# A change to a kernel

A Trainium2 kernel in raw Bass. Each change is traced through the code before it is run; then its result is given, and at the end why.

## The inputs

From the reference program:

~~~python
D_MODEL = 1024
BATCH = 1
SEQ = 256
DEPTH = 1
D_MIX = D_MODEL
RWKV_WIDTH = D_MIX // 2
RWKV_HEAD_DIM = 64
RWKV_HEADS = RWKV_WIDTH // RWKV_HEAD_DIM
DECAY_LORA = 64
ICLR_LORA = 64
GATE_LORA = 128
GLA_V_WIDTH = D_MIX - RWKV_WIDTH
GLA_HEADS = 4
GLA_DV = GLA_V_WIDTH // GLA_HEADS
GLA_DK = GLA_DV // 2
GLA_K_WIDTH = GLA_HEADS * GLA_DK
GLA_GATE_LORA = 16
GLA_TAU = 16.0
GLA_CHUNK = 16
N_GROUPS = 4
EXPERTS_PER_GROUP = 8
N_EXPERTS = N_GROUPS * EXPERTS_PER_GROUP
TOP_K = 2
D_EXPERT = 512
MOE_BLOCK = 128
RMS_EPS = 1e-6
RWKV_GN_EPS = 64e-5
RWKV_SPLITS = (RWKV_WIDTH, RWKV_WIDTH, RWKV_WIDTH, DECAY_LORA, DECAY_LORA, ICLR_LORA, ICLR_LORA, GATE_LORA)
GLA_SPLITS = (GLA_K_WIDTH, GLA_K_WIDTH, GLA_V_WIDTH, GLA_GATE_LORA, GLA_GATE_LORA, GLA_V_WIDTH)
RWKV_COLS = sum(RWKV_SPLITS)
D_IN_PROJ = RWKV_COLS + sum(GLA_SPLITS)
DEPTH_2 = 2
N_EVEN = (DEPTH_2 + 1) // 2
N_ODD = DEPTH_2 // 2
Q_BLOCK = 128
EPS = 1e-6
SB_HEADS = 8
SB_HEAD_DIM = 64
MLA_HEADS = 8
def setup_inputs(seed=0):
    out = dict(first_inputs(seed))
    for name, value in second_inputs(seed + 1).items():
        if name != "x":
            out[name + "_2"] = value
    return out
def setup_inputs(seed=0):
    import zlib
    import numpy as np
    out = dict(_drawn_inputs(seed))
    spreads = {}
    factors = {'rw_ln_b': 4.122,
     'moe_b_coarse': 3.5,
     'moe_b_fine': 3.016,
     'att_q_latent_norm_2': 5.425,
     'att_kv_latent_norm_2': 3.754,
     'att_q_norm_2': 3.385,
     'att_k_norm_2': 4.162,
     'ssm_norm_2': 42.958,
     'ssm_a_re_2': 200.0,
     'dffn_norm_2': 5.68,
     'moe_norm_2': 4.348,
     'ssm_a_im_2': 2.9,
     'ssm_log_dt_2': 2.913,
     'ssm_b_re_2': 2.863,
     'ssm_b_im_2': 3.255,
     'ssm_c_re_2': 2.995,
     'ssm_c_im_2': 2.827}
    for name, (base, spread) in spreads.items():
        noise = np.random.default_rng([zlib.crc32(name.encode()), seed]).standard_normal(out[name].shape)
        drawn = base * np.exp(spread * noise) if base else spread * noise
        out[name] = jnp.asarray(drawn.astype(out[name].dtype))
    for name, factor in factors.items():
        out[name] = (out[name] * factor).astype(out[name].dtype)
    return out
~~~

## The kernel

This version passes the check below. Parts that the changes do not touch are left out, as marked.

~~~python
from contextlib import ExitStack
import numpy as np
import concourse.bass as bass
from concourse import mybir
F32 = mybir.dt.float32
ALU = mybir.AluOpType
ACT = mybir.ActivationFunctionType
AXX = mybir.AxisListType.X
P = 128
T = 256
TT = T // P
D = 1024
KT = D // P
# ... lines 14 to 33 left out
N_E1, F1 = 32, 512
N_E2, F2 = 8, 3584
FC = 512
NFC = F2 // FC
CAP = P
HALF = CAP // 2
QUART = CAP // 4
THIRDS = 3 * QUART
# ... lines 42 to 59 left out
def constants():
# ... lines 61 to 71 left out
    for l in range(1, NLEV + 1):
        b = 2 ** l
        lev.append((ri // b == ci // b) & (ri % b >= b // 2) & (ci % b < b // 2))
# ... lines 75 to 80 left out
    k["before"] = r < c
# ... lines 82 to 98 left out
class Ring:
    def __init__(self, banks, filled, emptied, stages):
        self.banks, self.filled, self.emptied = banks, filled, emptied
        self.at, n = {}, 0
        for name, count in stages:
# ... lines 104 to 112 left out
    def take(self, eng, n):
        eng.wait_ge(self.filled, n + 1)
        return self.bank(n)
    def landed(self, eng, n):
        eng.wait_ge(self.emptied, n + 1)
# ... lines 118 to 127 left out
def block_kernel(nc, a, out):
    ctx = ExitStack()
    with ctx:
        def sb(name, shape, dt=F32, stack=None):
            return (stack or ctx).enter_context(nc.sbuf_tensor(name, shape, dt))
# ... lines 133 to 139 left out
        hT = sb("hT", [P, KT, T])
# ... lines 141 to 149 left out
        def cst(name, i=0, n=None):
            o, m = C0[name]
            n = m if n is None else n
# ... lines 153 to 187 left out
        S = sb("S", [P, NCH, 4, HD], stack=rw)
# ... lines 189 to 208 left out
        flat0, flat2, flath = [x[:].rearrange("p a b -> p (a b)") for x in (slot[0], slot[2], hT)]
# ... lines 210 to 252 left out
        yT = hT[:, 0:4, :]
# ... lines 254 to 256 left out
        hcos = hT[:, 4:8, :].rearrange("p (m c) b -> p m c b", m=2)
# ... lines 258 to 261 left out
        ffn = ExitStack()
        sg = sb("sg", [P, 2, T], stack=ffn)
        hact = sb("hact", [P, 2, 4, T], stack=ffn)
        lg = sb("lg", [P, TT, 36], stack=ffn)
        lm = sb("lm", [P, TT, 32], stack=ffn)
        top = sb("top", [P, TT, 8], stack=ffn)
        wexp = sb("wexp", [P, TT, N_E1], stack=ffn)
        msk = sb("msk", [P, TT, N_E1], stack=ffn)
        rank = sb("rank", [P, TT, N_E1], stack=ffn)
        cnt = sb("cnt", [P, 3], stack=ffn)
        over = sb("over", [P, 1], mybir.dt.int32, stack=ffn)
        sel = sb("sel", [P, 2, TT, CAP], stack=ffn)
        selT = sb("selT", [CAP, T], stack=ffn)
        xgT = sb("xgT", [P, 2, KT, CAP], stack=ffn)
        sgx = sb("sgx", [CAP, FC], stack=ffn)
        hsb = sb("hsb", [CAP, FC], stack=ffn)
        hTs = sb("hTs", [P, 4, CAP], stack=ffn)
        yacc = sb("yacc", [CAP, D], stack=ffn)
        packed8 = ExitStack()
        xgh = sb("xgh", [P, 2, KT, HALF], stack=packed8)
        selh = sb("selh", [P, 2, TT, CAP], stack=packed8)
        selTh = sb("selTh", [CAP, T], stack=packed8)
        yacch = sb("yacch", [CAP, FC], stack=packed8)
        hTh = hTs[:, :, :].rearrange("p a b -> p (a b)")[:, 0:4 * HALF].rearrange("p (a b) -> p a b", a=4)
        rank_o = sb("rank_o", [P, TT, N_E2], stack=packed8)
        wexp_o = sb("wexp_o", [P, TT, N_E2], stack=packed8)
        cnt8 = sb("cnt8", [P, 4, N_E2], stack=packed8)
        hot = sb("hot", [P, 2, N_E2, N_E2], stack=packed8)
        lineup = sb("lineup", [P, N_E2], mybir.dt.int32, stack=packed8)
        packed8.close()
# ... lines 292 to 297 stand in the diff
        part = hact_[0:2 * QUART, 2 * FC:4 * FC].rearrange("p (a b) -> p a b", a=2)
        hq = sg[:, :, :].rearrange("p a b -> p (a b)")[0:QUART, :]
        ffn.close()
        first_in = sem("first_in")
        tables_in = sem("tables_in")
        rows_in = sem("rows_in")
        x_in = sem("x_in")
        lora_in = sem("lora_in")
        up_in = sem("up_in")
        ssm_in = sem("ssm_in")
# ... lines 308 to 359 left out
        down_read = sem("down_read")
# ... lines 361 to 381 left out
        V = Ring(psum[0:4], v_filled, v_emptied, [
# ... lines 383 to 386 left out
            + [("mixT", 2), ("ln2", 2), ("route1", 1), ("ln2b", 2), ("route1b", 1), ("rank1", 1),
               ("att", 4), ("lat", 2), ("q_up", 4), ("kv_up", 4), ("wout2", 3),
               ("dffn", 2), ("wout2b", 1), ("dffnb", 2), ("ffn", 4 * NFC), ("ssm", 4), ("u", 2), ("glu", 3),
# ... lines 390 to 394 left out
        S_ = Ring(psum[4:8], s_filled, s_emptied, [
# ... lines 396 to 400 left out
            + [("ffn", 4 * NFC), ("glu", 4)])
# ... lines 402 to 407 left out
        class Experts:
            def __init__(self, name, count, nfc, used, last_s):
# ... lines 410 to 416 left out
                self.silu, self.sel_ready = sem(name + "_silu"), sem(name + "_sel_ready")
# ... lines 418 to 421 left out
            def items(self, first, last):
                out = []
                for c in range(self.nfc):
                    out += [f"gate{c}"] + [f"hT{c}"] * (not (first and c == 0)) + [f"up{c}"]
# ... lines 426 to 450 left out
        uses = [u + N_E1 // 2 - (i in (3, 4)) for i, u in enumerate(uses)]
        def weight_slot(e, j):
            return 6 + j if e == N_E1 - 1 and j < 2 else 3 * (e % 2) + j
        def weight_load(e, j):
            return 16 * (moe1_use[weight_slot(e, j)] + (1 if weight_slot(e, j) > 5 else e // 2 + 1))
        for n, i in (("a3", 0), ("a0", 1), ("a1", 2), ("a2", 3), ("p0", 4), ("p1", 5)):
# ... lines 457 to 464 left out
        moe1 = Experts("moe1", N_E1, 1, moe1_use, S_.at["rw1_h"] + 1)
        moe2 = Experts("moe2", N_E2, NFC, moe2_use, S_.at["glu"] + 3)
        class Mixed:
            def __init__(self):
                self.filled, self.emptied = sem("mixed_filled"), sem("mixed_emptied")
                self.gate_filled, self.silu = sem("mixed_gate_filled"), sem("mixed_silu")
# ... lines 471 to 477 left out
                for n in range(UNITS):
# ... lines 479 to 481 left out
                    self.seq.append((k, c))
                self.at = {u: n for n, u in enumerate(self.seq)}
                self.chosen = sorted(range(N_E2), key=self.first)
                stages = []
                for k in self.gathers(-1):
                    stages.append((("x", k), self.banks_of(k)))
                for n in range(UNITS + 1):
                    if n:
                        stages.append((("hT", n - 1), 1))
                    if n < UNITS:
                        stages.append((("hid", n), 1))
                    stages += [(("z", k), 4) for k in self.scatters(n)]
                    stages += [(("x", k), self.banks_of(k)) for k in self.gathers(n)]
                    stages += [(("selT", k), 1) for k in self.turns(n)]
                stages += [(("z", k), 4) for k in self.scatters(UNITS + 1)]
                self.ring = Ring(psum[0:4], self.filled, self.emptied, stages)
# ... lines 498 to 516 left out
                return max(i for i in range(n) if self.wide(self.seq[i][0]))
        mix2 = Mixed()
        class Quads:
            def __init__(self):
                self.filled, self.emptied = sem("quads_filled"), sem("quads_emptied")
                self.sel_ready, self.sel_weighted = sem("quads_sel_ready"), sem("quads_sel_weighted")
                self.hid_copied, self.y_copied = sem("quads_hid_copied"), sem("quads_y_copied")
                self.gate_sum, self.silu = sem("quads_gate_sum"), sem("quads_silu")
                self.hid_ready, self.y_half = sem("quads_hid_ready"), sem("quads_y_half")
                self.groups = N_E1 // 4
# ... lines 527 to 540 stand in the diff
        RW_ORDER = (6, 2, 3, 0, 1, 4, 5, 7)
        def rw_item(i):
            return S_.at["rw_k"] + i if i < 3 else S_.at["rw_rest"] + i - 3
        def either(eng, x, inline, dense, packed, gathered=None):
            def rest():
                if gathered is None:
                    dense(x)
                    return
                with eng.If(flag > 1):
                    dense(x)
                with eng.Else():
                    gathered(x)
            eng.wait_ge(route_known, 1 if x is moe1 else 2)
# ... lines 554 to 572 left out
        ROOTS = by_tile_("ln1") + ["gla", "kk"] + by_tile_("gn", "ln2", "halves") + ["lat", "heads"] + \
# ... lines 574 to 577 left out
        def _(sp):
            def load(name, src, ring=None, item=None):
                if isinstance(ring, Ring):
                    sp.wait_ge(ring.filled, item + 1)
                elif ring is not None:
                    sp.wait_ge(ring, item)
                i, n = loads[name]
                sp.dma_start(slot[i][:, 0:src.shape[1], 0:src.shape[2]], src).then_inc(slot_in[i], 16)
# ... lines 586 to 588 left out
            load("g2", a["w_in_gate"])
            load("g0", win(0))
            sp.dma_start(gw2[:], a["gw2"]).then_inc(tables_in, 16)
            load("g1", win(1))
            sp.dma_start(con[:, P:NCONST], a["con"][:, P:NCONST]).then_inc(tables_in, 16)
            sp.dma_start(rows[:], a["rows"].partition_broadcast(P)).then_inc(rows_in, 16)
            load("r3", a["w_in_rest"], S_, S_.at["gl_g"])
            load("g3", win(2), S_, S_.at["gl_qk"] + 1)
            load("r1", win(4), S_, S_.at["gl_v"] + 1)
            load("r0", win(3), S_, S_.at["gl_og"] + 1)
# ... lines 599 to 601 left out
            load("r2", win(5), S_, rw_item(2))
            sp.wait_ge(shifted, 8)
            sp.dma_start(g2, a["rw_g2"][0]).then_inc(gate_in, 16)
            load("o0", a["w_out"][0], S_, S_.at["rw1_tr"] + 5)
            load("o1", a["w_out"][1], v_emptied, V.at["rw1_r"] + 2)
            def flat_slot(i):
                return slot[i][:].rearrange("p a b -> p (a b)")
            def unit(parity, gate, up, down, vwait, swait):
                s = 3 * parity
                if vwait is not None:
# ... lines 612 to 614 left out
                if swait is not None:
                    sp.wait_ge(down_read, swait)
# ... lines 617 to 633 left out
            weight(0, 2, d1)
            weight(N_E1 - 1, 0, g1)
            weight(N_E1 - 1, 1, u1)
            for e in range(2, N_E1):
                if e < N_E1 - 1:
                    sp.wait_ge(gate_read, e - 1)
                    weight(e, 0, g1)
                    sp.wait_ge(gu_read, e - 1)
                    weight(e, 1, u1)
                sp.wait_ge(down_read, e - 1)
# ... lines 644 to 653 stand in the diff
            fg, fu, fd = a["dffn_w_gate_2"], a["dffn_w_up_2"], a["dffn_w_down_2"]
            for u in range(NFC):
                if u == 0:
                    vw, sw = None, None
                    sp.wait_ge(s_filled, S_.at["sqk"] + 4)
                elif u == 1:
                    vw, sw = None, None
                    sp.wait_ge(v_filled, V.at["wout2b"] + 1)
                    sp.dma_start(bT[:], a["bT"]).then_inc(ssm_in, 16)
                    sp.dma_start(cT[:], a["cT"]).then_inc(ssm_in, 16)
                else:
                    vw, sw = N_E1 + u - 1, N_E1 + u - 1
                unit(u % 2, fg[u], fu[u], fd[u], vw, sw)
            load("s0", a["ssm_w_in_2"][0], gu_read, N_E1 + NFC - 1)
            for n, k in (("s1", 0), ("s2", 1)):
                i, _ = loads[n]
                sp.wait_ge(down_read, N_E1 + NFC - 1)
# ... lines 671 to 679 left out
            for n in range(UNITS + 1):
                if n < UNITS:
# ... lines 682 to 685 left out
                    if n >= 2:
                        sp.wait_ge(gate_read, N_E1 + n - 1)
                    sp.dma_start(flat_slot(s), g2_[chunk(n), :, :].rearrange("o p n -> (o p) n")
                                 ).then_inc(slot_in[s], 16)
                    if n >= 2:
                        sp.wait_ge(gu_read, N_E1 + NFC + n - 1)
                    sp.dma_start(flat_slot(s + 1), u2_[chunk(n), :, :].rearrange("o p n -> (o p) n")
                                 ).then_inc(slot_in[s + 1], 16)
                if n:
                    s = 3 * ((n - 1) % 2) + 2
                    if n >= 3:
                        sp.wait_ge(down_read, N_E1 + NFC + n - 2)
# ... lines 698 to 706 left out
        def _(pe):
            def mm(o, l, r, start=True, stop=True):
                return nc.tensor.matmul(o, l, r, start=start, stop=stop)
# ... lines 710 to 725 left out
            def project_T(o, w, c, width=P):
                for k in range(KT):
                    last = mm(o, w[:, k, c:c + width], hT[:, k, :], k == 0, k == KT - 1)
                return last
            def project(o, w, t, c, n):
                for k in range(KT):
                    last = mm(o, hT[:, k, t * P:t * P + P], w[:, k, c:c + n], k == 0, k == KT - 1)
# ... lines 733 to 977 left out
            def mixed_half(t, c, ks):
                w = arrived(pe, f"o{c}")
                for k in ks:
                    last = mm(wout.bank(2 * t + c)[:, :], hT[:, k, t * P:t * P + P], w[:, k, :], k == 4, k == 3)
# ... lines 982 to 1051 left out
            def expert_hidden(parity, loaded, hid, vn, blocks, at=None):
                vf, ve, vp = hid
                i = 3 * parity if at is None else at
# ... lines 1055 to 1062 left out
            def expert_down(parity, loaded, hid, out_, vn, sn, norm=None):
                vf, ve, vp = hid
# ... lines 1065 to 1078 left out
            def expert(parity, loaded, hid, out_, vn, sn, at=None):
                expert_hidden(parity, loaded, hid, vn, range(4), at)
                expert_down(parity, loaded, hid, out_, vn, sn)
            def dense(x):
                hid, out_ = (x.hid_filled, x.hid_emptied, 0), (x.out_filled, x.out_emptied, 0)
                pairs = x.count * x.nfc // 2
                whole = pairs - 1 if x is moe1 else pairs
                with pe.Fori(0, whole) as i:
                    for s in range(2):
                        k = [x.used[3 * s + j] + i + 1 for j in range(3)]
                        expert(s, k, hid, out_, 8 * i + 4 * s + 4, 8 * i + 4 * s + 4)
                if x is moe1:
                    n = 8 * whole + 4
                    expert(0, [x.used[j] + pairs for j in range(3)], hid, out_, n, n)
                    expert(1, [1, 1, x.used[5] + pairs], hid, out_, n + 4, n + 4, 6)
            def gathered(x):
                def hidden(bank, b, half, parity, arrived_, at=None):
                    j = (3 * parity if at is None else at) + half
                    pe.wait_ge(slot_in[j], 16 * arrived_)
                    for q in range(KT):
                        last = mm(psum[bank % 4][:, :], xgT[:, b, q, :], slot[j][:, q, :], q == 0, q == KT - 1)
                    last.then_inc(x.x_filled, 1)
                def gather(n, b, bank):
                    for j in range(2):
                        if n is not None:
# ... lines 1104 to 1111 left out
                def turn_hidden(n, bank, up_item):
                    pe.wait_ge(x.x_emptied, up_item + 1)
                    o = psum[bank % 4]
                    for f in range(4):
                        last = nc.tensor.transpose(o[:, f * CAP:f * CAP + CAP], hsb[:, f * P:f * P + P], ident)
                    last.then_inc(x.x_filled, 1)
                def down_proj(n, c, parity, arrived_, before):
                    j = 3 * parity + 2
                    w = slot[j][:].rearrange("p a b -> p (a b)").rearrange("p (t n) -> p t n", t=4)
                    pe.wait_ge(slot_in[j], 16 * arrived_)
                    pe.wait_ge(x.x_emptied, n + 1)
                    if c == 0 and before is not None:
                        pe.wait_ge(x.y_emptied, 2 * before + 2)
                    for h in range(2):
                        for f in range(4):
                            last = mm(psum[4 + h][:, :], hTs[:, f, :], w[:, f, h * 512:h * 512 + 512],
                                      c == 0 and f == 0, c == x.nfc - 1 and f == 3)
                        if c == x.nfc - 1:
                            last.then_inc(x.y_filled, 1)
                    if c < x.nfc - 1:
                        last.then_inc(down_read, 1)
# ... lines 1133 to 1142 left out
                def one(i, k, base, first, last):
# ... lines 1144 to 1147 left out
                    for c in range(x.nfc):
# ... lines 1149 to 1154 left out
                        ahead_ = x is moe1 and last
                        if ahead_:
                            hidden(ph + at[f"gate{c}"], b, 0, par, 1, 6)
                        else:
                            hidden(ph + at[f"gate{c}"], b, 0, par, loaded(i, k, c, 0))
                        if f"hT{c}" in at:
                            n = base + at[f"hT{c}"]
                            pe.wait_ge(x.x_emptied, n - 3)
                            turn_hidden(n, ph + at[f"hT{c}"],
# ... lines 1164 to 1167 left out
                        if ahead_:
                            hidden(ph + at[f"up{c}"], b, 1, par, 1, 6)
                        else:
                            hidden(ph + at[f"up{c}"], b, 1, par, loaded(i, k, c, 1))
                        if f"hT{c}" in at:
                            ki, cc = (k, c - 1) if c else (k - 1, x.nfc - 1)
                            down_proj(base + at[f"hT{c}"], cc, 1 - par,
# ... lines 1175 to 1191 left out
                turn_hidden(n, x.phase(1, False) + len(x.items(False, True)), up_item)
                i = x.count // 2 - 1
                down_proj(n, x.nfc - 1, (x.nfc + x.nfc - 1) % 2, loaded(i, 1, x.nfc - 1, 2), x.count - 1)
                scatter(x.count - 1)
            def packed(x):
# ... lines 1197 to 1201 left out
                def hidden(n, part):
# ... lines 1203 to 1206 left out
                    if m.wide(k) and part == 0 and m.gates_before(n):
                        before = m.wide_before(n)
                        pe.wait_ge(m.silu, before + 1)
                        if ROOM[m.seq[before][0]] == THIRDS:
                            ring.landed(pe, ring.at["hid", before])
                    if ROOM[k] == CAP:
                        w = weights(n, part)
                        o = ring.claim(pe, ring.at["hid", n]) if part else psum[7]
# ... lines 1215 to 1218 left out
                    if ROOM[k] == THIRDS and part == 0:
                        gate, up = weights(n, 0), weights(n, 1)
                        for q in range(KT):
                            for i in range(4):
                                c_ = slice(QUART * min(i, 2), QUART * min(i, 2) + QUART)
                                last = mm(psum[7][QUART * i:QUART * i + QUART, :], xgT[:, b, q, c_],
# ... lines 1225 to 1227 left out
                    if ROOM[k] == THIRDS:
                        o, up = ring.claim(pe, ring.at["hid", n]), slot[3 * (n % 2) + 1]
# ... lines 1230 to 1235 left out
                    if part == 0:
                        o = ring.claim(pe, ring.at["hid", n])
                        weights(n, 0)
                        weights(n, 1)
                    else:
                        o = ring.bank(ring.at["hid", n])
# ... lines 1242 to 1248 left out
                def turn_hidden(n):
                    ring.landed(pe, ring.at["hid", n])
                    o = ring.claim(pe, ring.at["hT", n])
                    w = ROOM[m.seq[n][0]]
                    for f in range(4):
                        last = nc.tensor.transpose(o[:, f * w:f * w + w], hsb[0:w, f * P:f * P + P], ident[0:w, 0:w])
                    last.then_inc(ring.filled, 1)
                def down_proj(n):
                    k, c = m.seq[n]
                    w = weights(n, 2)[:].rearrange("p a b -> p (a b)").rearrange("p (t n) -> p t n", t=4)
                    ring.landed(pe, ring.at["hT", n])
                    lane = m.lane(k)
                    if m.wide(k) and c == 0 and lane:
                        pe.wait_ge(m.y_emptied, 2 * lane)
                    if ROOM[k] == CAP:
                        for h in range(2):
                            for f in range(4):
                                last = mm(psum[4 + h][:, :], hTs[:, f, :], w[:, f, h * 512:h * 512 + 512],
                                          c == 0 and f == 0, c == NFC - 1 and f == 3)
                            if c == NFC - 1:
                                last.then_inc(m.y_filled, 1)
                    elif ROOM[k] == THIRDS:
                        for f in range(4):
                            for i in range(4):
                                c_ = slice(QUART * min(i, 2), QUART * min(i, 2) + QUART)
                                last = mm(psum[4][QUART * i:QUART * i + QUART, :], hTs[:, f, c_],
                                          w[:, f, (i // 3) * 512:(i // 3) * 512 + 512],
                                          c == 0 and f == 0, c == NFC - 1 and f == 3)
                        if c == NFC - 1:
                            last.then_inc(m.y_filled, 1)
                        for f in range(2):
                            for i in range(2):
                                last = mm(psum[5][HALF * i:HALF * i + HALF, :], hTs[:, f + 2 * i, 0:HALF],
                                          w[:, f + 2 * i, 512:1024], c == 0 and f == 0, c == NFC - 1 and f == 1)
                        if c == NFC - 1:
                            last.then_inc(m.y_filled, 1)
                    else:
                        if c == 0 and lane:
                            pe.wait_ge(m.yh_emptied, lane)
                        for f in range(4):
                            for h in range(2):
                                last = mm(psum[6][64 * h:64 * h + 64, :], hTh[:, f, :],
                                          w[:, f, h * 512:h * 512 + 512],
                                          c == 0 and f == 0, c == NFC - 1 and f == 3)
                        if c == NFC - 1:
                            last.then_inc(m.yh_filled, 1)
                    if c < NFC - 1:
                        last.then_inc(down_read, 1)
# ... lines 1297 to 1318 left out
                for n in range(UNITS + 1):
                    if n < UNITS:
                        hidden(n, 0)
                    if n:
                        turn_hidden(n - 1)
                    if n < UNITS:
                        hidden(n, 1)
                    if n:
                        down_proj(n - 1)
# ... lines 1328 to 1335 left out
            def quads(x):
# ... lines 1337 to 1339 left out
                    return slot[weight_slot(e, j)]
                def hidden(e):
                    g, c = e // 4, slice(QUART * (e % 4), QUART * (e % 4) + QUART)
                    if e % 4 == 0:
                        ring.landed(pe, ring.at["x", g] + 1)
                    w = [weights(e, 0), weights(e, 1)]
                    o = ring.claim(pe, ring.at["hid", e])
                    for q in range(KT // 2):
                        for i in range(4):
                            k = q + KT // 2 * (i // 2)
# ... lines 1350 to 1357 stand in the diff
                                                   ident[0:QUART, 0:QUART])
                    last.then_inc(ring.filled, 1)
                def down_proj(e):
                    w = weights(e, 2)[:].rearrange("p a b -> p (a b)").rearrange("p (t n) -> p t n", t=4)
                    ring.landed(pe, ring.at["hT", e])
                    o = ring.claim(pe, ring.at["y", e])
# ... lines 1364 to 1370 stand in the diff
                    ring.landed(pe, ring.at["y", 4 * g + 3])
                    for j in range(4):
                        t, c = j // 2, j % 2
                        mm(ring.claim(pe, ring.at["z", g] + j)[:, :], selTq[:, t * P:t * P + P],
                           yq[:, c * 512:c * 512 + 512]).then_inc(ring.filled, 1)
                def turn_choice(g):
                    pe.wait_ge(m.sel_weighted, g + 1)
                    o = ring.claim(pe, ring.at["selT", g])
# ... lines 1379 to 1385 stand in the diff
                        scatter(g - 1)
                    if j == 1:
# ... lines 1388 to 1395 stand in the diff
                pe.wait_ge(m.sel_ready, g + 1)
                for j in range(2):
                    o = ring.claim(pe, ring.at["x", g] + j)
                    for q in range(4):
                        c = (4 * j + q) * P
                        for t in range(TT):
                            last = mm(o[:, q * P:q * P + P], xn[:, t, c:c + P], sel[:, g % 2, t, :], t == 0, t == 1)
                    last.then_inc(ring.filled, 1)
            def gather_mixed(k):
                m, ring = mix2, mix2.ring
# ... lines 1406 to 1417 left out
            def experts(x, rank_item, *sparse):
                pe.wait_ge(ranked, 1 if x is moe1 else 2)
                b = V.claim(pe, rank_item)
                n = x.count
                mm(b[:, 0:n], cst("before"), msk[:, 0, 0:n])
                mm(b[:, n:2 * n], cst("before"), msk[:, 1, 0:n], True, False)
# ... lines 1424 to 1428 left out
                if x is moe1:
# ... lines 1430 to 1542 left out
            out_proj(("p0", "p1"), "wout2", "dffn")
# ... lines 1544 to 1547 left out
            hid, out_ = (V.filled, V.emptied, V.at["ffn"]), (S_.filled, S_.emptied, S_.at["ffn"])
            for u in range(NFC + 1):
                if u < NFC:
                    expert_hidden(u % 2, arrivals(u), hid, V.at["ffn"] + 4 * u, (0,))
                if u:
                    expert_down((u - 1) % 2, arrivals(u - 1), hid, out_, V.at["ffn"] + 4 * u - 4, S_.at["ffn"] + 4 * u - 4,
                                "ssm" if u == NFC else None)
                if u < NFC:
                    expert_hidden(u % 2, arrivals(u), hid, V.at["ffn"] + 4 * u, (1, 2, 3))
# ... lines 1557 to 1626 left out
        def _(act):
# ... lines 1628 to 1715 left out
            for d in range(DIRS):
# ... lines 1717 to 1728 left out
                if d:
                    for t in range(TT):
                        empty(S_.at["rw1_gate"] + t, (gate_[:, t, :], whole, 1.0))
                    for j in range(2):
                        empty(S_.at["rw1_mixg"] + j, (hT[:, 4 + 2 * j:6 + 2 * j, :].rearrange("p a b -> p (a b)"),
# ... lines 1734 to 1747 left out
            for t in range(TT):
                b = V.take(act, V.at["mixT"] + t)
                f(hT[:, 0:4, t * P:t * P + P], b[:, :].rearrange("p (k c) -> p k c", k=4), ACT.Copy
# ... lines 1751 to 1760 left out
            def gathered(x):
                def one(i, k, base, first, last):
                    at = {n: j for j, n in enumerate(x.items(first, last))}
                    ph = x.phase(k, first)
                    for c in range(x.nfc):
                        act.wait_ge(x.x_filled, base + at[f"gate{c}"] + 1)
                        if not (first and c == 0):
                            up = at[f"up{c - 1}"] if c else x.back[f"up{x.nfc - 1}"]
                            act.wait_ge(x.x_emptied, base + up + 1)
                        f(sgx[:, :], psum[(ph + at[f"gate{c}"]) % 4][:, :], ACT.Silu).then_inc(x.silu, 1)
                x.walk(act, one)
            for t in range(TT):
                root(f"ln2{t}", st[:, 6 + t:7 + t], st[:, 4 + t:5 + t])
            for t in range(TT):
                act.wait_ge(logit_max, t + 1)
                f(lg[:, t, 0:4], lg[:, t, 0:4], ACT.Exp, bias=st[:, 10 + t:11 + t], accum_out=st[:, 12 + t:13 + t])
                f(wexp[:, t, :], lm[:, t, :], ACT.Exp, bias=st[:, 14 + t:15 + t])
# ... lines 1778 to 1792 stand in the diff
                        ring.landed(act, ring.at["y", e - 1])
                    f(part[:, 1, :], b[2 * QUART:CAP, :], ACT.Copy).then_inc(m.y_copied, 1)
            either(act, moe1, False, dense, quads, gathered)
            act.wait_ge(half_done, 1)
            for t in range(TT):
                f(xgT[:, t, :, :].rearrange("p a b -> p (a b)"), x_sb[:, t, :], ACT.Square,
                  accum_out=st[:, t:t + 1]).then_inc(half_squares, 1)
            for t in range(TT):
                root(f"halves{t}", st[:, 32 + 2 * t:34 + 2 * t], st[:, 36 + 2 * t:38 + 2 * t])
# ... lines 1802 to 1836 left out
            for hp in range(HP):
# ... lines 1838 to 1845 left out
                empty(pair_item("stick", hp), (hT[:, hp, :], lambda b: b[:, 0:T], 1.0))
                empty(pair_item("latent", hp), (hT[:, 4 + hp, :], lambda b: b[:, 0:T], 1.0))
# ... lines 1848 to 1851 left out
            for u in range(NFC):
                gates(V.at["ffn"], V.at["ffn"] + 4 * u, 0, V.filled, V.emptied, silu_done)
# ... lines 1854 to 1874 left out
            def packed(x):
                m, ring = mix2, mix2.ring
                for n, (k, c) in enumerate(m.seq):
# ... lines 1878 to 1881 left out
                    else:
                        src = ring.take(act, ring.at["hid", n])
                    act.sem_inc(gate_read, 1)
                    if n:
                        ring.landed(act, ring.at["hid", n - 1])
                    f(sgx[rows_, :], src[rows_, :], ACT.Silu).then_inc(m.silu, 1)
                    if ROOM[k] == THIRDS:
                        b = ring.take(act, ring.at["hid", n])
# ... lines 1890 to 1977 left out
        def _(dve):
            own = Own(dve, dve_own)
            vec = nc.vector
            def tt(o, x, y, op):
                return vec.tensor_tensor(o, x, y, op)
            def ts(o, x, s1, op0, s2=None, op1=None):
                return vec.tensor_scalar(o, x, s1, s2, op0, op1) if op1 is not None else \
# ... lines 1985 to 1993 left out
            def flat(x):
                return x.rearrange("p a b -> p (a b)")
# ... lines 1996 to 2021 left out
            def turned(name, t, j):
                b = V.take(dve, tile_item(name, t, j))
                tt(hT[:, 4 * j:4 * j + 4, t * P:t * P + P], b[:, :].rearrange("p (k c) -> p k c", k=4),
# ... lines 2025 to 2087 left out
            for d in range(DIRS):
                dve.wait_ge(gl_val, d + 2)
                own(tt(flat(gR[:, d]), gP[:, d, 0, :], flat(qkT[:, 0:2, :]), ALU.mult))
                own(tt(flat(gK[:, d]), gP[:, d, 1, :], flat(qkT[:, 2:4, :]), ALU.mult))
                own.settle()
                tt(flat(gKh[:, d]), gP[:, d, 2, :], flat(qkT[:, 2:4, :]), ALU.mult).then_inc(gl_ops, 1)
# ... lines 2094 to 2187 left out
            own(tt(flat(BK[:, 1]), sca[:, 2, :], sca[:, 0, :], ALU.subtract))
            own(tt(flat(BKh[:, 1]).rearrange("p (k s) -> p k s", s=CH), spread(by_chunk[:, :, CH - 1], CH),
# ... lines 2190 to 2195 left out
            do(tt(flat(kk[:, :, :]), flat(kk[:, :, :]), kkn, ALU.mult))
            dve.wait_ge(rw_kd, 1)
            do(tt(sca[:, 1, :], sca[:, 1, :], flat(kk[:, :, :]), ALU.mult))
# ... lines 2199 to 2201 left out
            own(tt(flat(BKh[:, 0]), flat(BKh[:, 0]), sca[:, 1, :], ALU.mult))
            own(tt(flat(BK[:, 0]), flat(BK[:, 0]), sca[:, 1, :], ALU.mult))
# ... lines 2204 to 2353 left out
            def unit_hidden(hid, n, silus, parity, blocks):
                vf, ve, vp, done = hid
# ... lines 2356 to 2360 left out
            def unit_out(out_, sn, credit, weight, added=None):
                sf, se, sp_ = out_
                dve.wait_ge(se, sn + credit)
                for t in range(TT):
                    for c in range(2):
# ... lines 2366 to 2369 left out
                        if added is not None:
                            dve.wait_ge(se, sn + 2 * t + c + 1)
                            added(t, c)
                dve.sem_inc(down_read, 1)
            def unit(hid, out_, n, sn, credit, silus, parity, weight):
                unit_hidden(hid, n, silus, parity, range(4))
# ... lines 2376 to 2378 left out
            def dense(x):
                dve.sem_inc(x.hid_emptied, 4)
                dve.sem_inc(x.out_emptied, 4)
                if x is moe2:
# ... lines 2383 to 2394 left out
            def gathered(x):
                gain = "moe" if x is moe2 else "ln2"
# ... lines 2397 to 2400 left out
                def take(n):
                    dve.wait_ge(x.x_filled, n + 1)
# ... lines 2403 to 2410 left out
                def outputs(e):
# ... lines 2412 to 2414 left out
                    dve.sem_inc(down_read, 1)
# ... lines 2416 to 2423 left out
                def one(i, k, base, first, last):
# ... lines 2425 to 2430 left out
                    for c in range(x.nfc):
                        dve.wait_ge(x.silu, x.nfc * e + c + 1)
                        dve.sem_inc(gate_read, 1)
                        dve.sem_inc(x.x_emptied, 1)
                        if f"hT{c}" in at:
                            take(base + at[f"hT{c}"])
                            vec.tensor_copy(hTs[:, :, :].rearrange("p a b -> p (a b)"),
                                            psum[(ph + at[f"hT{c}"]) % 4][:, :]).then_inc(x.x_emptied, 1)
                        take(base + at[f"up{c}"])
                        tt(hsb[:, :], psum[(ph + at[f"up{c}"]) % 4][:, :], sgx[:, :], ALU.mult).then_inc(x.x_emptied, 1)
# ... lines 2441 to 2462 left out
            def packed(x):
# ... lines 2464 to 2472 left out
                def turned_hidden(n):
                    b = ring.take(dve, ring.at["hT", n])
# ... lines 2475 to 2478 left out
                    else:
                        vec.tensor_copy(flat(hTh), b[:, 0:4 * HALF]).then_inc(ring.emptied, 1)
                def gated(n):
                    b = ring.take(dve, ring.at["hid", n])
                    dve.wait_ge(m.silu, n + 1)
                    w = ROOM[m.seq[n][0]]
                    if w == CAP:
                        tt(hsb[:, :], b[:, :], sgx[:, :], ALU.mult).then_inc(ring.emptied, 1)
                    elif w == THIRDS:
                        c = sum(ROOM[k] == THIRDS for k, _ in m.seq[:n + 1])
                        tt(hsb[HALF:w, :], psum[7][w:CAP, :], sgx[HALF:w, :], ALU.mult)
                        dve.wait_ge(m.up_copied, c)
                        signal(tt(part[:, 1, :], b[0:HALF, :], part[:, 0, :], ALU.add), m.up_sum, c)
                        tt(hsb[0:HALF, :], part[:, 1, :], sgx[0:HALF, :], ALU.mult).then_inc(ring.emptied, 1)
                    else:
                        tt(hsb[0:HALF, :], b[HALF:CAP, :], sgx[0:HALF, :], ALU.mult).then_inc(ring.emptied, 1)
                    dve.sem_inc(gu_read, 1)
                def outputs(n):
# ... lines 2497 to 2513 left out
                    dve.sem_inc(down_read, 1)
# ... lines 2515 to 2546 left out
            def quads(x):
                m, ring = quads1, quads1.ring
                def weigh(g):
                    for t in range(TT):
                        o = by_expert(sel[:, g % 2, t, :])
                        ins = tt(o, o, spread(wexp[:, t, 4 * g:4 * g + 4], QUART), ALU.mult)
                    ins.then_inc(m.sel_weighted, 1)
                def places(g):
                    for j in range(2):
                        b = ring.take(dve, ring.at["x", g] + j)
                        tt(xgT[:, g % 2, 4 * j:4 * j + 4, :], b[:, :].rearrange("p (q c) -> p q c", q=4),
                           spread(pcol("ln2", 4 * j, 4), P), ALU.mult).then_inc(ring.emptied, 1)
                def halves(o, b, i, j):
                    rows_ = slice(QUART * j, QUART * j + QUART)
                    return tt(o, b[rows_, :], part[rows_, i, :], ALU.add)
                def add(g):
                    for j in range(4):
                        t, c = j // 2, j % 2
# ... lines 2565 to 2584 stand in the diff
                        b = ring.take(dve, ring.at["selT", g])
# ... lines 2586 to 2593 stand in the diff
                    halves(yq[rows_, 0:512], b, 1, 0).then_inc(m.y_half, 1)
                    halves(yq[rows_, 512:1024], b, 1, 1).then_inc(ring.emptied, 1)
                add(m.groups - 1)
                dve.wait_ge(m.y_half, N_E1)
                ring.landed(dve, ring.total - 1)
            def in_order(b):
                n = N_E2
                iota = cst("iota")[:, 0:n]
                key, pos, spare = cnt8[:, 1, :], cnt8[:, 2, :], cnt8[:, 3, :]
                do(vec.tensor_copy(cnt8[:, 0, :], b[:, 2 * n:3 * n]))
# ... lines 2604 to 2620 left out
            def by_order():
                n = N_E2
                for src, dst in ((rank, rank_o), (wexp, wexp_o)):
# ... lines 2624 to 2626 left out
                    if dst is rank_o:
# ... lines 2628 to 2631 left out
            def choose_quad(g):
                m = quads1
                for t in range(TT):
                    ins = tt(by_expert(sel[:, g % 2, t, :]), tiled(cst("iota")[:, 0:QUART], 4),
                             spread(rank[:, t, 4 * g:4 * g + 4], QUART), ALU.is_equal)
                ins.then_inc(m.sel_ready, 1)
# ... lines 2638 to 2645 left out
            def ranks(k, x, item):
# ... lines 2647 to 2649 left out
                if x is moe2:
# ... lines 2651 to 2656 left out
                if x is moe2:
# ... lines 2658 to 2661 left out
                choose_quad(0)
                do(ts(cnt[:, 1:2], cnt[:, 0:1], QUART + 0.5, ALU.is_ge))
# ... lines 2664 to 2674 left out
            def half_means(t):
# ... lines 2676 to 2680 left out
                signal(ts(b, st[:, 2 + t:3 + t], st[:, 4 + t:5 + t], ALU.mult, EPS, ALU.add), meansq,
                       ROOTS.index(f"halves{t}") + 1)
            def half_scale(t):
                r = slice(32 + 2 * t, 34 + 2 * t)
                rooted_(f"halves{t}")
# ... lines 2686 to 2768 left out
            strictly = cst("before").unsqueeze(1).unsqueeze(1).to_broadcast([P, 2, 2, P])
# ... lines 2770 to 2907 left out
            hid, out_ = (V.filled, V.emptied, V.at["ffn"], silu_done), (S_.filled, S_.emptied, S_.at["ffn"])
            for u in range(NFC + 1):
                if u < NFC:
                    unit_hidden(hid, V.at["ffn"] + 4 * u, 4 * u, u % 2, (0,))
                if u:
                    unit_out(out_, S_.at["ffn"] + 4 * u - 4, 0, lambda t: 1.0, dense_added if u == NFC else None)
                if u < NFC:
                    unit_hidden(hid, V.at["ffn"] + 4 * u, 4 * u, u % 2, (1, 2, 3))
# ... lines 2916 to 2918 left out
            dve.wait_ge(S_.emptied, S_.at["ffn"] + 4 * NFC)
# ... lines 2920 to 3009 left out
def layout(x):
# ... lines 3011 to 3029 left out
    w_in, att = x["w_in"], x["att_w_in_2"]
    return {
# ... lines 3032 to 3035 left out
        "att_w_in_2": across(att[:, :, 0:1536]),
        "att_w_latent": across(att[:, :, 1536:], 416)[0],
        "att_w_out_2": across(x["att_w_out_2"]),
# ... lines 3039 to 3073 left out
~~~

## The check

Each version is built for the chip and then run in the instruction-level simulator with its race detector on. The run must end, and the outputs must be finite and agree with the reference within bounds. A version can fail by a data race, a semaphore race, a deadlock, NaN or inf, wrong values, a read of memory that it has not written, or a refusal by the build. The simulator fills memory that was never written with NaN and refuses most reads of bytes that still belong to an earlier tile.

## Change 1, to the kernel above

~~~diff
--- before.py
+++ after.py
@@ -292,6 +292,7 @@
         yq = sb("yq", [P, D], stack=ffn)
         selTq = sb("selTq", [P, T], stack=ffn)
         hTq = sb("hTq", [P, 4, QUART], stack=ffn)
+        hTl = sb("hTl", [P, 4, QUART], stack=ffn)
         slot += [sb(f"slot{i}", [P, KT, FC], stack=ffn) for i in (6, 7)]
         hact_ = hact[:, :, :, :].rearrange("p a b c -> p (a b c)")
         gq, uq = hact_[0:QUART, 0:FC], hact_[0:QUART, FC:2 * FC]
@@ -527,14 +528,21 @@
                 stages = [(("x", 0), 2)]
                 for e in range(N_E1):
                     g, j = e // 4, e % 4
-                    stages.append((("hid", e), 1))
+                    if e < N_E1 - 1:
+                        stages.append((("hid", e), 1))
                     if j == 0 and g:
                         stages.append((("z", g - 1), 4))
                     if j == 1:
                         stages.append((("selT", g), 1))
                     if j == 2 and g + 1 < self.groups:
                         stages.append((("x", g + 1), 2))
-                    stages += [(("hT", e), 1), (("y", e), 1)]
+                    if e == N_E1 - 3:
+                        stages.append((("hid", N_E1 - 1), 1))
+                    if e == N_E1 - 2:
+                        stages.append((("hT", N_E1 - 1), 1))
+                    if e < N_E1 - 1:
+                        stages.append((("hT", e), 1))
+                    stages.append((("y", e), 1))
                 stages.append((("z", self.groups - 1), 4))
                 self.ring = Ring(psum, self.filled, self.emptied, stages)
         quads1 = Quads()
@@ -644,10 +652,10 @@
                 weight(e, 2, d1)
             load("a3", a["att_w_latent"], gu_read, N_E1)
             load("a0", a["att_w_in_2"][0])
-            load("a1", a["att_w_in_2"][1], down_read, N_E1)
+            load("a1", a["att_w_in_2"][1], down_read, N_E1 - 1)
             load("a2", a["att_w_in_2"][2])
             load("p0", a["att_w_out_2"][0])
-            load("p1", a["att_w_out_2"][1])
+            load("p1", a["att_w_out_2"][1], down_read, N_E1)
             sp.wait_ge(mixed, 3)
             sp.dma_start(wq_up[:], a["att_w_q_up_2"][0].rearrange("(t p) n -> p t n", p=P)).then_inc(up_in, 16)
             sp.dma_start(wkv_up[:], a["att_w_kv_up_2"][0]).then_inc(up_in, 16)
@@ -1350,8 +1358,8 @@
                             last = mm(o[QUART * i:QUART * i + QUART, :], xgT[:, g % 2, k, c], w[i % 2][:, k, :],
                                       q == 0, q == KT // 2 - 1)
                     last.then_inc(ring.filled, 1)
-                def turn_hidden(e):
-                    pe.wait_ge(m.hid_ready, e + 1)
+                def turn_hidden(e, n):
+                    pe.wait_ge(m.hid_ready, n)
                     o = ring.claim(pe, ring.at["hT", e])
                     for f in range(4):
                         last = nc.tensor.transpose(o[:, f * QUART:f * QUART + QUART], hq[:, f * P:f * P + P],
@@ -1364,7 +1372,7 @@
                     for q in range(2):
                         for i in range(4):
                             f = q + 2 * (i // 2)
-                            last = mm(o[QUART * i:QUART * i + QUART, :], hTq[:, f, :],
+                            last = mm(o[QUART * i:QUART * i + QUART, :], (hTq if e < N_E1 - 1 else hTl)[:, f, :],
                                       w[:, f, (i % 2) * 512:(i % 2) * 512 + 512], q == 0, q == 1)
                     last.then_inc(ring.filled, 1)
                 def scatter(g):
@@ -1379,7 +1387,7 @@
                     for t in range(TT):
                         last = nc.tensor.transpose(o[:, t * P:t * P + P], sel[:, g % 2, t, :], ident)
                     last.then_inc(ring.filled, 1)
-                for e in range(N_E1):
+                for e in range(N_E1 - 2):
                     g, j = e // 4, e % 4
                     hidden(e)
                     if j == 0 and g:
@@ -1388,8 +1396,15 @@
                         turn_choice(g)
                     if j == 2 and g + 1 < m.groups:
                         gather_quad(g + 1)
-                    turn_hidden(e)
+                    if e == N_E1 - 3:
+                        hidden(N_E1 - 1)
+                    turn_hidden(e, e + 1)
                     down_proj(e)
+                hidden(N_E1 - 2)
+                turn_hidden(N_E1 - 1, N_E1 - 1)
+                turn_hidden(N_E1 - 2, N_E1)
+                down_proj(N_E1 - 2)
+                down_proj(N_E1 - 1)
                 scatter(m.groups - 1)
             def gather_quad(g):
                 m, ring = quads1, quads1.ring
@@ -1778,15 +1793,22 @@
                 f(st[:, 18 + t:19 + t], top[:, t, 1:2], ACT.Exp, bias=st[:, 14 + t:15 + t]).then_inc(logit_exp, 1)
             def quads(x):
                 m, ring = quads1, quads1.ring
-                for e in range(N_E1):
+                def hid(e, n, before):
                     b = ring.take(act, ring.at["hid", e])
                     act.sem_inc(gate_read, 1)
                     act.sem_inc(gu_read, 1)
-                    if e:
-                        ring.landed(act, ring.at["hid", e - 1])
+                    if before is not None:
+                        ring.landed(act, ring.at["hid", before])
                     f(part[:, 0, :], b[2 * QUART:CAP, :], ACT.Copy).then_inc(m.hid_copied, 1)
-                    act.wait_ge(m.gate_sum, e + 1)
+                    act.wait_ge(m.gate_sum, n)
                     f(sgx[0:QUART, :], gq[:, :], ACT.Silu).then_inc(m.silu, 1)
+                for e in range(N_E1):
+                    if e < N_E1 - 2:
+                        hid(e, e + 1, e - 1 if e else None)
+                    if e == N_E1 - 3:
+                        hid(N_E1 - 1, N_E1 - 1, N_E1 - 3)
+                    if e == N_E1 - 2:
+                        hid(e, N_E1, N_E1 - 1)
                     b = ring.take(act, ring.at["y", e])
                     act.sem_inc(down_read, 1)
                     if e:
@@ -2565,20 +2587,28 @@
                         b = ring.take(dve, ring.at["z", g] + j)
                         o = x_sb[:, t, c * 512:c * 512 + 512]
                         tt(o, b[:, :], o, ALU.add).then_inc(ring.emptied, 1)
+                def both_halves(e, n):
+                    b = ring.take(dve, ring.at["hid", e])
+                    dve.wait_ge(m.hid_copied, n)
+                    halves(gq[:, :], b, 0, 0).then_inc(m.gate_sum, 1)
+                    halves(uq[:, :], b, 0, 1).then_inc(ring.emptied, 1)
+                def product(e, n):
+                    dve.wait_ge(m.silu, n)
+                    ring.landed(dve, ring.at["hid", e])
+                    tt(hq[:, :], uq[:, :], sgx[0:QUART, :], ALU.mult).then_inc(m.hid_ready, 1)
+                def hidden_turned(e):
+                    b = ring.take(dve, ring.at["hT", e])
+                    vec.tensor_copy(flat((hTq if e < N_E1 - 1 else hTl)[:, :, :]), b[:, 0:P]).then_inc(ring.emptied, 1)
                 places(0)
                 for e in range(N_E1):
                     g, j = e // 4, e % 4
                     if j == 0:
                         weigh(g)
-                    b = ring.take(dve, ring.at["hid", e])
-                    dve.wait_ge(m.hid_copied, e + 1)
-                    halves(gq[:, :], b, 0, 0).then_inc(m.gate_sum, 1)
-                    halves(uq[:, :], b, 0, 1).then_inc(ring.emptied, 1)
-                    if j == 1 and g + 1 < m.groups:
-                        choose_quad(g + 1)
-                    dve.wait_ge(m.silu, e + 1)
-                    ring.landed(dve, ring.at["hid", e])
-                    tt(hq[:, :], uq[:, :], sgx[0:QUART, :], ALU.mult).then_inc(m.hid_ready, 1)
+                    if e < N_E1 - 2:
+                        both_halves(e, e + 1)
+                        if j == 1 and g + 1 < m.groups:
+                            choose_quad(g + 1)
+                        product(e, e + 1)
                     if j == 0 and g:
                         add(g - 1)
                     if j == 1:
@@ -2586,8 +2616,16 @@
                         vec.tensor_copy(selTq[:, :], b[:, 0:T]).then_inc(ring.emptied, 1)
                     if j == 2 and g + 1 < m.groups:
                         places(g + 1)
-                    b = ring.take(dve, ring.at["hT", e])
-                    vec.tensor_copy(flat(hTq[:, :, :]), b[:, 0:P]).then_inc(ring.emptied, 1)
+                    if e == N_E1 - 3:
+                        both_halves(N_E1 - 1, N_E1 - 1)
+                    if e == N_E1 - 2:
+                        both_halves(e, N_E1)
+                        hidden_turned(N_E1 - 1)
+                        product(e, N_E1)
+                    if e < N_E1 - 1:
+                        hidden_turned(e)
+                    if e == N_E1 - 3:
+                        product(N_E1 - 1, N_E1 - 1)
                     b = ring.take(dve, ring.at["y", e])
                     dve.wait_ge(m.y_copied, e + 1)
                     rows_ = slice(QUART * j, QUART * j + QUART)
~~~

### Trace

1. Hunks in order.
- SBUF: `hTl = sb("hTl", [P, 4, QUART], stack=ffn)`, 4*32*4 = 512 B per partition, placed before slots 6 and 7.
- `Quads` stages: `hid31` moves to after `selT7`, and `hT31` to before `hT30`.
- SP: `a1` waits for `down_read` N_E1-1 instead of N_E1, and `p1` gains a wait for N_E1.
- PE `turn_hidden(e, n)`: the `hid_ready` threshold becomes a parameter.
- PE `down_proj`: expert 31 reads `hTl`.
- PE loop: stops after e=29 and adds an explicit tail.
- ACT: `hid(e, n, before)` with a new order.
- DVE: helpers `both_halves`, `product`, `hidden_turned` with a new order, touching `gq`, `uq`, `hq`, `hTq`, `hTl`.

2. Ring order against PE claims. For e=28 the stages are hid28, z6 (4), hT28, y28. From e=29, with a = the index of hid29: hid29 a, selT7 a+1, hid31 a+2, hT29 a+3, y29 a+4, hid30 a+5, hT31 a+6, hT30 a+7, y30 a+8, y31 a+9, z7 a+10..13. PE issues hidden(29), `turn_choice(7)`, hidden(31), turn_hidden(29,30), down_proj(29), hidden(30), turn_hidden(31,31), turn_hidden(30,32), down_proj(30), down_proj(31), scatter(7). The two orders are identical. At e=0, hid0 comes first and no z precedes it, as before; at e=2, x1 precedes hT2, matching `gather_quad(1)`. The item total is unchanged: 32 each of hid, hT and y.

3. Do the ring's `emptied` increments follow the same order? DVE at e=29 issues both_halves(29) (hid29), product(29), selT7 copy, both_halves(31) (hid31), hidden_turned(29) (hT29), product(31), y29. At e=30: both_halves(30) (hid30), hidden_turned(31) (hT31), product(30), hidden_turned(30) (hT30), y30. At e=31: y31 only. The item order is a, a+1, ..., a+9. Only DVE increments `emptied`, so a count names one item. This closes.

4. Counter thresholds. ACT runs hid(29,30,28), hid(31,31,29), y29, hid(30,32,31), y30, y31. `hid_copied`, `gate_sum`, `silu` and `hid_ready` each count 29 as the 30th, 31 as the 31st and 30 as the 32nd. DVE uses 30, 31, 32 in both_halves and product in that order, and PE waits for `hid_ready` 30, 31, 32 for transposes of 29, 31, 30. All agree. At a middle trip, e=13 uses 14 everywhere, the old value.

5. Deadlock? At e=29, PE hidden(31) needs only its weights, places(7) (already awaited at hidden(28)) and an old bank. DVE needs `silu` 30 for product(29); ACT needs `gate_sum` 30, given by halves(gq) of 29. DVE then takes selT7, which PE issued after `sel_weighted` 8, given by weigh(7) at e=28. ACT hid(31) needs hid29 landed, already given. PE turn_hidden(29) needs `hid_ready` 30, given before selT7 is taken. DVE hidden_turned(29) follows that, product(31) gets `silu` 31 without PE, and y29 needs down_proj(29), which needs hT29 landed.

6. The tail: PE hidden(30) runs after down_proj(29). ACT reaches hid(30) after y29's copy and DVE reaches both_halves(30) after y29's sums. PE turn_hidden(31) has its 31. DVE hidden_turned(31) takes it, then product(30) gives 32, PE transposes 30, DVE copies, and the two down projections go. Ring claims: y30 (a+8) reuses hid29's bank, z7 items a+10..13 reuse the banks of hid31, hT29, y29 and hid30, all emptied earlier. No cycle.

7. Is `hq` overwritten while a transpose reads it? product(31) follows `ring.take(dve, ring.at["hT", e])` for 29, whose increment is on the last transpose of 29. product(30) follows the take of hT31. The Trainium skill's TensorE page has matmuls start and complete in program order, so the last increment covers four transposes. Closed.

8. Is `sgx` overwritten while product reads it? ACT's Silu of 31 may run before PE transposes 29, so the earlier chain through PE is gone. ACT waits for `gate_sum` 31, incremented by halves(gq) of 31, which DVE issues after product(29). The Trainium skill's PSUM page calls the VectorE queue strict FIFO, and its VectorE page says the next op does not start until the pipe empties; its warnings concern a read after a write, and this is a read followed by a later operation. The printed `weigh` likewise signals only its second write while PE reads both. For 30, `gate_sum` 32 follows product(31) on DVE in the same way. Closed by that increment.

9. `uq` and `gq`. both_halves(31) writes `gq` after product(29) waited for `silu` 30, so ACT's read is done. It writes `uq` after product(29) read it on the same engine, with selT7's copy and halves(gq) between: a write after a read in FIFO order. For 30 the same holds, with y29's work between. The read after write of `uq` keeps `ring.landed(dve, ring.at["hid", e])`: for 31 the threshold is a+3 and for 30 it is a+6. Both name DVE's own increments of the right item.

10. `part[:, 0, :]`. ACT hid(31) waits for hid29 landed and hid(30) for hid31 landed; both are the direct predecessors in the new order. `part[:, 1, :]` keeps y order, y29, y30, y31, each awaiting the one before. ACT and DVE do not read one hid bank together, because DVE waits for `hid_copied` first.

11. `hTq` and `hTl`. hidden_turned(30) writes `hTq` after DVE took y29, so down_proj(29) has read it. `hTl` has one writer, hidden_turned(31), all 128 elements through `b[:, 0:P]`, matching the flat [P, 4*32]; down_proj(31) waits for hT31 landed. It is an SBUF float32 operand of the same shape as `hTq`, legal for TensorE.

12. Weights. hidden(31) uses slots 6 and 7, loaded ahead by `weight(N_E1 - 1, 0, g1)` and its partner, not the slots 3 and 4 of expert 29. hidden(30) uses slots 0 and 1; its loads wait for `gate_read` and `gu_read` 29, meaning hid0..hid28. Slot 5 for expert 31 waits for `down_read` 30, given by ACT on taking y29. No load waits on a count reordered before its read.

13. SP tail. `a3` and `a0` go to slots 0 and 1 after `gu_read` 32; the 32nd is hid30, their last reader, and `sem_inc` follows the ring take. `a1` goes to slot 2, expert 30's down weights; `down_read` 31 follows y30. `a2` and `p0` go to slots 3 and 4, last read by hidden(29), earlier than 32. `p1` goes to slot 5, expert 31's down weights, after `down_read` 32. Could the dense or gathered branch break the 31? Both process experts in index order with one down increment per expert for moe1, and they use slots 6 and 7 for expert 31's gate and up, so 31 follows expert 30's down read. Closed.

14. Space and aliasing. `hTl` moves slots 6 and 7 up by 512 B. The tensors sharing the region and the waits before the early loads of slots 6 and 7 are in left-out lines, so neither total nor overlap can be formed. The packed8 tensors beneath are used in the second mixture, after this one. This remains the unseen risk.

15. Weighing. Every count, claim and buffer reuse traced agrees with the new order. The riskiest new access is Silu of 31 writing `sgx` before PE has consumed product(29); `act.wait_ge(m.gate_sum, n)` with n=31 closes it through DVE's queue order. What is left is the 512 B shift. The forecast is a pass.

Verdict before the run: it passes the check (chance of passing: 82 in 100).

### Result

The version failed with a data race.

~~~text
RaceCondition: Single-core race (core 0)
WRITE(hact) without proper synchronization with prior op READ(hact) which is DVE instruction #587, but this WRITE is only synchronized with DVE instructions through #586.
Prior Instruction I-13084 : DVE TensorTensor wait:S[quads_emptied]>=139 out=[dt.float32@sg_set:[[512, 32], [1, 512]]] in=[dt.float32@hact_set+512:[[2048, 32], [1, 512]], dt.float32@sgx_set:[[512, 32], [1, 512]]] op=AluOpType.mult  update:S[quads_hid_ready]++1
Current Instruction I-13090 : DVE TensorTensor out=[dt.float32@hact_set+512:[[2048, 32], [1, 512]]] in=[dt.float32@ps4_set+16384:[[512, 32], [1, 512]], dt.float32@hact_set+66560:[[2048, 32], [1, 512]]] op=AluOpType.add  update:S[quads_emptied]++1
~~~

## Trying a fix

The prior operation, I-13084, reads `uq` (`hact_set+512`) and raises `quads_hid_ready`. The ring has 152 items, so hid29 is item 138 and its `landed` wait is `quads_emptied>=139`: this is `product(29)`, DVE #587. I-13090 reads `ps4`; hid31 is item 140, bank 4, so it is the `uq` sum of `both_halves(31)`, synchronised only through #586. Formerly the take of hT, behind PE's `hid_ready` wait, separated the two. `both_halves(N_E1 - 1, N_E1 - 1)` now precedes hT29, and selT7 proves nothing about `product(29)`. Queue order, on which step 9 relied, is insufficient. `both_halves(30)` likewise follows `product(31)` before hT31 is taken. Both need a wait on the preceding product's completion; inside `both_halves`, `hid_ready` at `n - 1` supplies 30 and 31 and keeps the new order.

~~~diff
--- before.py
+++ after.py
@@ -2589,4 +2589,6 @@
                         tt(o, b[:, :], o, ALU.add).then_inc(ring.emptied, 1)
                 def both_halves(e, n):
+                    if e >= N_E1 - 2:
+                        dve.wait_ge(m.hid_ready, n - 1)
                     b = ring.take(dve, ring.at["hid", e])
                     dve.wait_ge(m.hid_copied, n)
~~~

Each late pair of sums now starts after the preceding product has completed, so `uq` is free. The same wait precedes `gate_sum`, which also covers the ACT write of `sgx`. Counts 30 and 31 come from earlier DVE instructions, needing no other engine, and the next increment of `hid_ready` follows each wait, so neither a deadlock nor a semaphore race arises. The 512 B shift of slots 6 and 7 may still hide a fault, but a pass is favoured. Chance of passing: 86 in 100.

The patched version passed the check.

The pass confirms the wait inside `both_halves` and the new order of experts 31 and 30; it was not run on a chip. The patch cures the fault with a real completion edge and keeps the whole change. It gives up only DVE's freedom to start those sums before the preceding product has completed. No run tested the edge for expert 30, or the cover for `sgx`, alone. No other printed place needs mending.

## Why change 1 failed

The deciding rule is the race detector's, shown by its message: program order on DVE does not order a later write behind an earlier read; a wait or an explicit drain has to prove that the read completed. Before the change, from expert 1 on, the sums into `gq` and `uq` came after DVE took hT of the previous expert, and that take carried the proof.

What a chip would do here was not run. The skill pages make VectorE's queue strict FIFO and report stale same-engine reads after writes.

The trace in hindsight. Step 9 is wrong: "a write after a read in FIFO order". It took issue order for completion and counted selT7's copy as protection. Step 2's PE order shows why that copy gives none: `turn_choice(7)` and `hidden(31)` both precede `turn_hidden(29, 30)` on PE, so neither take can carry `hid_ready` 30.

Step 8 leans on queue order for `sgx` in another way: ACT waits for `gate_sum` 31, incremented by halves(gq) of 31, which DVE issues after `product(29)`. It cited the pipe-drain sentence and left out that the VectorE page adds that a next op that is not held starts earlier. The `weigh` comparison concerns two writes read later by PE, not this pair. No run reported `sgx`, so whether the detector would have objected there is open.

Expert 30 has the same gap for `uq`: y29 depends on hT29, not on `product(31)`, so "For 30 the same holds" is also false. Step 15 carries the error on: not every "buffer reuse traced agrees with the new order", for the reuse of `uq` does not. The removed order, hT of e taken before hid of e+1, was printed in the diff and showed the lost edge. The patched version orders `uq` and `sgx` for both experts.

To carry over. When a reordering in raw Bass moves a DVE write ahead of a wait, such as a ring take, that used to stand between it and an earlier read of the same bytes, trace which awaited semaphore proves that read complete; under this checker, DVE issue order alone is not enough.
